# A change to a kernel

A Trainium2 kernel in raw Bass. Each change is traced through the code before it is run; then its result is given, and at the end why.

## The inputs

From the reference program:

~~~python
D_MODEL = 2048
BATCH = 1
SEQ = 256
DEPTH = 2
GRID_W = 64
CTX_LEN = 256
HEAD_DIM = 128
BLOCK = 128
ROPE_THETA = 10000.0
EPS = 1e-6
NEG_INF = -1e30
A_HEADS = 8
A_KV_HEADS = 2
A_GROUP = A_HEADS // A_KV_HEADS
WINDOW = 128
A_WIDTH = A_HEADS * HEAD_DIM
A_KV = A_KV_HEADS * HEAD_DIM
B_WIDTH = 1024
HYENA_ORDER = 2
HYENA_BANDS = 16
HYENA_EMB = 1 + 2 * HYENA_BANDS
HYENA_HID = 64
SHORT_CONV = 3
DECAY_TARGET = 1e-2
DECAY_MAX = abs(math.log(DECAY_TARGET)) / 0.3
DECAY_MIN = abs(math.log(DECAY_TARGET)) / 1.5
C_HEADS = 8
C_KV_HEADS = 2
C_GROUP = C_HEADS // C_KV_HEADS
C_WIDTH = C_HEADS * HEAD_DIM
C_KV = C_KV_HEADS * HEAD_DIM
M_HEADS = 8
Q_LORA = 512
KV_LORA = 256
NOPE_DIM = 128
ROPE_DIM = 64
V_DIM = 128
QK_DIM = NOPE_DIM + ROPE_DIM
M_WIDTH = M_HEADS * V_DIM
BRANCH = A_WIDTH + B_WIDTH
EVEN_SPLIT = (A_WIDTH, A_KV, A_KV, 3 * B_WIDTH, BRANCH)
ODD_SPLIT = (C_WIDTH, C_KV, C_KV, Q_LORA, KV_LORA, ROPE_DIM, BRANCH)
EVEN_IN = sum(EVEN_SPLIT)
~~~

The reference program's inputs, by name, type and shape:

~~~text
x: float32 [1, 256, 2048]
c: float32 [1, 2048]
ctx: float32 [1, 256, 2048]
c_ctx: float32 [2048]
ada_w: float32 [2, 2048, 6144]
ada_b: float32 [2, 6144]
norm_g: float32 [2, 2048]
w_out: float32 [2, 2048, 2048]
ev_w_in: float32 [1, 2048, 6656]
ev_qn_g: float32 [1, 128]
ev_kn_g: float32 [1, 128]
ev_sink: float32 [1, 8]
ev_conv_w: float32 [1, 3, 3072]
ev_conv_b: float32 [1, 3072]
hy_w1: float32 [1, 33, 64]
hy_b1: float32 [1, 64]
hy_f1: float32 [1, 64]
hy_w2: float32 [1, 64, 64]
hy_b2: float32 [1, 64]
hy_f2: float32 [1, 64]
hy_w3: float32 [1, 64, 4096]
hy_bias: float32 [1, 2, 1024]
od_w_in: float32 [1, 2048, 4416]
od_qn_g: float32 [1, 128]
od_kn_g: float32 [1, 128]
od_cq_g: float32 [1, 512]
od_ckv_g: float32 [1, 256]
od_wuq: float32 [1, 512, 1536]
od_wukv: float32 [1, 256, 2048]
od_mq_g: float32 [1, 192]
od_mk_g: float32 [1, 192]
~~~

## The kernel

This version passes the check below. Parts that the changes do not touch are left out, as marked.

~~~python
from contextlib import ExitStack
import numpy as np
import concourse.bass as bass
from concourse import mybir
ACT = mybir.ActivationFunctionType
ALU = mybir.AluOpType
AX = mybir.AxisListType
F32 = mybir.dt.float32
F32R = mybir.dt.float32r
P = 128
D = 2048
SEQ = 256
CTX = 256
T = SEQ + CTX
KT = D // P
HD = 128
# ... lines 17 to 23 left out
SCALE_H = float(HD) ** -0.5
SCALE_M = float(192) ** -0.5
# ... lines 26 to 67 left out
def shape_constants():
# ... lines 69 to 71 left out
    batch = np.zeros((P, 240), f32)
    batch[:, 112:128] = 1.0
    pick = np.zeros((P, 8, P), f32)
# ... lines 75 to 78 left out
    blocks64 = np.zeros((P, P), f32)
# ... lines 80 to 127 left out
def sbuf_map(nc):
    b = Plan()
    base = 16512
    at = {}
    for region, size in (("U", 65536), ("HL", 32768), ("RAW", 16384), ("EX", 8192), ("ADA", 24576), ("S", 47104), ("C", 13824),
                         ("V", 4352)):
        at[region] = base
        base += size
    assert base <= 229368
    def put(name, region, offset, shape, dt=F32):
        t = nc.alloc_sbuf_tensor_at(name, shape, dt, offset=at[region] + offset)
        return t
    K = 1024
# ... lines 141 to 148 left out
    b.cols = put("cols", "V", 0, [P, 280])
# ... lines 150 to 154 left out
    b.small = put("small", "V", 2208, [P, 4])
# ... lines 156 to 228 left out
    b.kn = put("kn", "S", 0, [P, HEADS, T])
    b.ckv = put("ckv", "S", 0, [P, 2, T])
    b.kgqa = put("kgqa", "S", 4 * K, [P, KV, T])
    b.krpre = put("krpre", "S", 8 * K, [P, T])
    b.vpre1 = put("vpre1", "S", 10 * K, [P, KV, T])
    b.vmla = put("vmla", "S", 16 * K, [P, 4, 1024])
    b.qr = put("qr", "S", 32 * K, [P, 4, 256])
    b.kr = put("kr", "S", 36 * K, [P, T])
    b.qrx = put("qrx", "S", 38 * K, [P, 4, P])
    b.prob1 = put("prob1", "S", 40 * K, [P, 2, T])
    b.rs1 = put("rs1", "S", 44 * K, [P, T])
    b.silu = put("silu", "S", 44 * K, [P, 2, 256])
    b.silu0 = put("silu0", "U", 60 * K, [P, 2, 256])
    b.qo = put("qo", "ADA", 0, [P, 16, 256])
    b.ckvh = put("ckvh", "ADA", 16 * K, [P, 2, T], F32R)
    b.ckvl = put("ckvl", "ADA", 20 * K, [P, 2, T], F32R)
    b.probT1 = put("probT1", "EX", 0, [P, 4, 256])
    b.sq1 = put("sq1", "EX", 4 * K, [P, 2, T])
# ... lines 247 to 252 stand in the diff
    views = {}
    for name, width in (("ident", P), ("ones", P), ("batch", 256), ("pick", 8 * P), ("swap128", P), ("swap64", P),
                    ("blocks64", P), ("ch", 256), ("sh", 256), ("cr", 256), ("sr", 256), ("mask", 512)):
        views[name] = b.core[:, at_col:at_col + width]
        at_col += width
    b.ident, b.ones, b.batch = views["ident"], views["ones"], views["batch"]
    b.pick = views["pick"].rearrange("p (j m) -> p j m", j=8)
    b.swap128, b.swap64, b.blocks64 = views["swap128"], views["swap64"], views["blocks64"]
# ... lines 261 to 263 left out
COL = {"ada_b": 0, "norm_g": 96, "conv_w": 128, "conv_b": 200, "ev_qn": 224, "ev_kn": 225, "od_qn": 226,
# ... lines 265 to 275 left out
def ada_piece(nc, dve, b, s, p):
# ... lines 277 to 285 left out
    else:
        dve.wait_ge(s.ada_lat, p if both else sum(16 for c in range(chunk) if ada_both(c)))
# ... lines 288 to 310 left out
def ada_fold(nc, dve, b, s, chunk):
    dve.wait_ge(s.ada_used, KT * (chunk + 1))
    if ada_both(chunk):
        dve.wait_ge(s.ada_lat, sum(16 for c in range(chunk + 1) if ada_both(c)))
# ... lines 315 to 318 left out
        last = nc.vector.tensor_reduce(b.ada_part[:, v, :], acc[:, v, :].rearrange("p (n i) -> p n i", i=32), AX.X, ALU.add,
                                       apply_transpose=True)
        last.then_inc(s.ada_folded, 1)
def ada_folds(chunk):
    return sum(2 if ada_both(c) else 1 for c in range(chunk + 1))
# ... lines 324 to 328 left out
        last = nc.tensor.matmul(bank[32 * c:32 * c + 32, 0:8 * vecs].rearrange("p (v j) -> p v j", v=vecs),
                                b.quads[:], part[:, c], start=True, stop=True)
    last.then_inc(s.ada_summed, 1)
def ada_store(nc, dve, b, s, bank, chunk):
# ... lines 333 to 335 left out
    bias = b.cols[:, COL["ada_b"] + 48 * layer + 8 * n:COL["ada_b"] + 48 * layer + 8 * n + 8]
    nc.vector.tensor_tensor(
        b.ada[:, layer, 0:vecs, 8 * n:8 * n + 8], bank[:, 0:8 * vecs].rearrange("p (v j) -> p v j", v=vecs),
        bias.unsqueeze(1).to_broadcast([P, vecs, 8]), ALU.add).then_inc(s.ada_stored, 1)
# ... lines 340 to 363 left out
def start_block(nc, blk, b, s, ps, g):
    @blk.sync
    def _(sp):
# ... lines 367 to 369 left out
        for p in range(ADA_PIECES):
# ... lines 371 to 374 left out
            if p == 2:
                sp.dma_start(b.lag[:], g.lag.rearrange("p (a c) -> p a c", a=2)).then_inc(s.core_in, 16)
                sp.dma_start(b.sink[:], g.ev_sink.to_broadcast((P, HEADS))).then_inc(s.core_in, 16)
# ... lines 378 to 385 left out
    def _(pool):
        for o in range(2):
            for side in range(2):
                pool.dma_start(b.w3[o][64 * side:64 * side + 64, :],
                               g.hy_w3[0, :, 2048 * o + BW * side:2048 * o + BW * side + BW]).then_inc(s.flt_in, 16)
# ... lines 391 to 407 left out
    def _(pe):
# ... lines 409 to 411 left out
        nc.tensor.transpose(ps[6][:, 238:278], b.rows[0:40, 2, :], b.ident[0:40, 0:40]).then_inc(s.colsT, 1)
# ... lines 413 to 514 left out
    def _(act):
        a = nc.scalar
        act.wait_ge(s.condt_in, 1)
        a.activation(b.condt[:], b.cols[:, 238:270], ACT.Tanh, scale=0.5).then_inc(s.curved, 1)
# ... lines 519 to 521 left out
        for side in range(2):
            a.activation(b.mlp2[64 * side:64 * side + 64, :], b.mlp0[:], ACT.Sin).then_inc(s.curved, 1)
        def keep_spectra(f, parts):
            for m in parts:
# ... lines 526 to 528 left out
                a.activation(b.kstage[:, f % 2, m, :], ps[2 + m // 2 if m % 2 else 4 + m // 2], ACT.Copy).then_inc(
                    s.k_scaled, 1)
        def shift(j):
            act.wait_ge(s.ada_stored, 3 * (j + 1))
            for k in range(4 * j, 4 * j + 4):
# ... lines 534 to 537 left out
                for v in range(2):
                    a.activation(b.nu[:, k % 2, 256 * v:256 * v + 256], b.hT[:, k, 256 * v:256 * v + 256], ACT.Identity,
                                 scale=b.gain[:, v, k:k + 1], bias=b.ada[:, 0, v, k:k + 1]).then_inc(s.norm_shifted, 1)
        for tick in range(ADA_PIECES):
# ... lines 542 to 550 left out
            if filter_stage(tick) is not None:
                f, stage = filter_stage(tick)
                if stage == 1:
                    act.wait_ge(s.flt_sum, 2 * f + 1)
                    a.activation(b.sabs[:], ps[4], ACT.Copy).then_inc(s.row_kept, 1)
                if stage == 3:
                    keep_spectra(f, (1, 3))
            if tick == SQUARE_TICK + 2:
                act.wait_ge(s.x_summed, KT)
                a.activation(b.sqrow[:], ps[1], ACT.Copy).then_inc(s.row_kept, 1)
            if tick == SQUARE_TICK + 3:
                act.wait_ge(s.norm_summed, 1)
                a.activation(b.nrs[:, 0:4], ps[1][:, 0:4], ACT.Sqrt, scale=1.0 / D, bias=b.small[:, 0:1]).then_inc(
                    s.norm_root, 1)
            if tick % 4 == 3:
# ... lines 566 to 569 left out
                a.activation(b.arow[:, grp % 2], ps[7], ACT.Copy).then_inc(s.row_kept, 1)
            if tick in (SQUARE_TICK, SQUARE_TICK + 1):
                act.wait_ge(s.x_in, 64)
                for k in range(8 * (tick - SQUARE_TICK), 8 * (tick - SQUARE_TICK) + 8):
                    if k >= 8:
                        act.wait_ge(s.x_summed, k - 7)
                    a.activation(b.xsq[k % 8 // 4][:, k % 4, :], b.hT[:, k, :], ACT.Square).then_inc(s.x_squared, 1)
# ... lines 577 to 583 left out
    def _(dve):
# ... lines 585 to 650 left out
        def modulation(grp):
            j, shifts = divmod(grp, 2)
            dve.wait_ge(s.ada_summed, grp + 1)
            at = 4 * j if shifts else KT + 4 * j
# ... lines 655 to 707 left out
def norm_block(nc, blk, b, s, ps, g, t):
# ... lines 709 to 746 left out
    def _(act):
# ... lines 748 to 754 left out
        for k in range(KT):
# ... lines 756 to 759 left out
            for v in range(2):
                nc.scalar.activation(b.nu[:, k % 2, 256 * v:256 * v + 256], b.ntmp[:, k % 4, 256 * v:256 * v + 256],
                                     ACT.Identity, scale=b.gain[:, v, k:k + 1],
                                     bias=b.ada[:, 1, v, k:k + 1]).then_inc(s.norm_shifted, 1)
# ... lines 764 to 786 left out
def load_raw(sp, b, s, t, src, shape):
    if t >= 2:
        sp.wait_ge(s.lo_done, t - 1)
    width = shape[0] * shape[1]
# ... lines 791 to 796 left out
def split_high(nc, act, b, s, t, width=D):
    act.wait_ge(s.raw_landed[t % 2], 16 * (t // 2 + 1))
    if t >= 2:
        act.wait_ge(s.proj_done, t - 1)
    if width == D // 2:
        nc.scalar.activation(halves(b.wh[:, t % 2, :]), twice(b.raw[:, t % 2, 0:width]), ACT.Copy).then_inc(s.hi_done, 1)
        return
    nc.scalar.activation(b.wh[:, t % 2, 0:width], b.raw[:, t % 2, 0:width], ACT.Copy).then_inc(s.hi_done, 1)
def split_low(nc, dve, b, s, t, width=D):
# ... lines 806 to 821 left out
def product(nc, pe, b, s, t, bank, first=0, count=2, ready=None):
# ... lines 823 to 842 left out
        last = nc.tensor.matmul(out, wl[:, k, :], b.xh[:, seg, k, :], start=False, stop=(k == KT - 1))
# ... lines 844 to 875 left out
def layer0_block(nc, blk, b, s, banks, ps, g):
    t0 = 0
# ... lines 878 to 949 left out
    def _(pe):
# ... lines 951 to 1009 left out
        def scores(u):
# ... lines 1011 to 1018 left out
            for q in range(2):
                at = 256 * part + P * q
                lhs = b.qk[kv][:, 1 + head, at:at + P]
# ... lines 1022 to 1094 left out
    def _(act):
        a = nc.scalar
        def drain(i):
            kind, col = l0_tile(i)
            bank = ps[i % 2]
            act.wait_ge(s.proj_done, t0 + i + 1)
            if kind == "conv":
# ... lines 1102 to 1108 left out
                a.activation((b.cz, b.cx1, b.cx2)[r // 2][:, r % 2, :], bank, ACT.Identity,
                             scale=b.cols[:, COL["conv_w"] + 24 + tile:COL["conv_w"] + 25 + tile],
                             bias=b.cols[:, COL["conv_b"] + tile:COL["conv_b"] + tile + 1]).then_inc(s.conv_mid, 1)
# ... lines 1112 to 1155 left out
        def exps(u):
# ... lines 1157 to 1163 left out
            for q in range(2):
                at = 4 * (n // 2) + 2 * (n % 2) + q
                a.activation(b.prob[:, q, 0:keys], ps[2 + q][:, 0:keys], ACT.Exp, bias=b.nb[:, q:q + 1],
                             scale=b.qscale[:, kv, at:at + 1], accum_out=b.rowsum[:, q:q + 1]).then_inc(s.exped, 1)
            a.activation(b.es[:], b.nb[:], ACT.Exp, bias=b.sink[:, head:head + 1]).then_inc(s.es_ready, 1)
        def copy_probT(u):
# ... lines 1170 to 1172 left out
            half = 1 + (u % 2 == 0)
            a.activation(b.probT[:, 0:2 * half, :], banks[:, 4:4 + half, :].rearrange("p b (k t) -> p (b k) t", k=2),
                         ACT.Copy).then_inc(s.probT_ready, 1)
        for i in range(L0_TILES):
# ... lines 1177 to 1196 left out
            if 0 <= kv < KV and r == 7:
# ... lines 1198 to 1200 left out
                a.activation(b.rq[:], ps[4].rearrange("p (c j w) -> p j c w", c=4, j=4)[:, :, :, 0], ACT.Sqrt,
                             scale=1.0 / HD, bias=b.small[:, 0:1]).then_inc(s.rs_step, 1)
# ... lines 1203 to 1207 left out
    def _(dve):
        v = nc.vector
        def drain(i):
            kind, col = l0_tile(i)
            bank = ps[i % 2]
            if kind == "conv":
# ... lines 1214 to 1218 left out
                v.scalar_tensor_tensor(out=buf[:, :, 1:256], in0=view2(bank)[:, :, 0:255], scalar=b.cols[:, w:w + 1],
                                       in1=buf[:, :, 1:256], op0=ALU.mult, op1=ALU.add).then_inc(s.conv_tap, 1)
                dve.wait_ge(s.conv_tap, i + 1)
                w += 48
                v.scalar_tensor_tensor(out=buf[:, :, 0:255], in0=view2(bank)[:, :, 1:256], scalar=b.cols[:, w:w + 1],
                                       in1=buf[:, :, 0:255], op0=ALU.mult, op1=ALU.add).then_inc(s.drained_dve, 1)
# ... lines 1225 to 1241 left out
        def spectra(f):
# ... lines 1243 to 1249 left out
            for pair, (kc, ks) in enumerate(((0, 1), (2, 3))):
                cos, sin = view2(ps[2 + 2 * pair]), view2(ps[3 + 2 * pair])
                dve.wait_ge(s.spectrum, 4 * f + 2 * pair + 2)
                v.tensor_tensor(b.spec[:, 2 * pair], cos, K(kc), ALU.mult).then_inc(s.spec_mul, 1)
# ... lines 1254 to 1256 left out
                v.tensor_tensor(b.spec[:, 2 * pair + 1], sin, K(kc), ALU.mult).then_inc(s.spec_mul, 1)
# ... lines 1258 to 1260 left out
        def mix(f):
            grp, o = f // 2, f % 2
            for c in range(2):
# ... lines 1264 to 1274 left out
                v.tensor_tensor(view2(out)[:, :, 0:P], even, b.odd[:, c], ALU.add).then_inc(s.joined, 1)
# ... lines 1276 to 1280 left out
        def rope(kv, j):
# ... lines 1282 to 1293 left out
            v.tensor_tensor(lat, lat, swapped, ALU.add).then_inc(s.roped, 1)
        def scale_key(kv):
            dve.wait_ge(s.rs_step, 3 * kv + 1)
            v.reciprocal(b.rs[:], b.rs[:]).then_inc(s.rs_ready, 1)
# ... lines 1298 to 1300 left out
        def query_scales(kv):
            rq = b.rq[:].rearrange("p j c -> p (j c)")
            dve.wait_ge(s.rs_step, 3 * kv + 3)
            v.reciprocal(rq, rq).then_inc(s.rs_ready, 1)
# ... lines 1305 to 1317 left out
        def softmax(u):
# ... lines 1319 to 1321 left out
            v.tensor_reduce(b.mx[:], banks[:, 2:4, 0:keys], AX.X, ALU.max).then_inc(s.mx_ready, 1)
# ... lines 1323 to 1326 left out
            for q in range(2):
                at = 4 * (n // 2) + 2 * (n % 2) + q
# ... lines 1329 to 1332 left out
            v.tensor_tensor(b.den[:], b.rowsum[:], b.es[:], ALU.add).then_inc(s.den_ready, 1)
# ... lines 1334 to 1336 left out
            v.reciprocal(b.rden[:], b.den[:]).then_inc(s.rden_ready, 1)
# ... lines 1338 to 1417 left out
def out_block(nc, blk, b, s, banks, ps, g, layer, t0):
    segs = 2 - layer
    width = 256 * segs
    done = lambda count: 2 * KT * layer + count
    @blk.sync
    def _(sp):
        def h_load(j):
            if j >= 2:
                sp.wait_ge(s.out_added, done(segs * (j - 1)))
            sp.dma_start(b.hres[:, j % 2, 0:width], (g.hT, g.hres_d)[layer][:, j, 0:width]).then_inc(
# ... lines 1428 to 1463 left out
    def _(pe):
# ... lines 1465 to 1473 left out
        for i in range(OUT_TILES):
# ... lines 1475 to 1478 left out
            elif layer:
                pe.wait_ge(s.odd_drained, len(FILLS))
# ... lines 1481 to 1487 left out
    def _(act):
        def copy_out(grp):
# ... lines 1490 to 1492 left out
            for r in range(2):
                nc.scalar.activation(b.otok[:, grp % 2, r, :], ps[2 + 2 * (grp % 2) + r], ACT.Copy).then_inc(
                    s.out_copied, 1)
        if layer == 0:
            for k in range(KT):
                act.wait_ge(s.out_o_in[k % ORING], 16 * (k // ORING + 1))
                nc.scalar.activation(b.xh[:, :, k, :], b.orow[:, k % ORING, :].rearrange("p (v t) -> p v t", v=2),
                                     ACT.Copy).then_inc(s.out_o_high, 1)
# ... lines 1501 to 1508 left out
    def _(dve):
# ... lines 1510 to 1514 left out
        for i in range(OUT_TILES):
# ... lines 1516 to 1519 left out
            dve.wait_ge(s.proj_done, t0 + i + 1)
            dve.wait_ge(s.out_res_in[i % 2], 16 * (i // 2 + 1 + KT // 2 * layer))
            for v in range(segs):
                cols = slice(256 * v, 256 * v + 256)
                nc.vector.scalar_tensor_tensor(out=b.hT[:, i, cols], in0=ps[i % 2][:, cols],
                                               scalar=b.ada[:, layer, v, 32 + i:33 + i], in1=b.hres[:, i % 2, cols],
                                               op0=ALU.mult, op1=ALU.add).then_inc(s.out_added, 1)
            if layer == 0:
                for p in out_pieces(i):
# ... lines 1529 to 1539 stand in the diff
        return [("ckv", i, T)]
    if i == 2:
        return [("kr", 0, T)]
    if i < 5:
        return [("k", i - 3, T)]
    if i < 7:
        return [("v", i - 5, T)]
    if i < 15:
# ... lines 1548 to 1564 stand in the diff
    return 0 <= m < len(FILLS) and FILLS[m][0] in kinds
def count_fills(m, kinds):
    return sum(f[0] in kinds for f in FILLS[:max(m + 1, 0)])
def closes_norm(m):
    if not fill_is(m, NORMED):
        return False
    return (FILLS[m][1] + 1) % GROUPED.get(FILLS[m][0], 1) == 0
def count_norms(m):
# ... lines 1573 to 1580 stand in the diff
    return [m for m in range(len(FILLS)) if fill_is(m, ROTATED) and swap_step(m) == step]
def swaps_before(step):
# ... lines 1583 to 1596 stand in the diff
    if kind == "kr":
        return g.od_kr.rearrange("p (k n) -> p k n", k=KT), (KT, 64)
    tile = {"ckv": 16, "k": 8, "v": 10, "q": 0, "cq": 12, "gate": 18}[kind] + n
    return g.od_tiles[tile].rearrange("p (k n) -> p k n", k=KT), (KT, P)
def l1_place(b, kind, n):
    if kind == "vm":
        return b.vmla[:, n % 4, 512 * (n // 4):512 * (n // 4) + 512]
    if kind == "kr":
# ... lines 1605 to 1611 stand in the diff
    rotated = wuq[0, :, 192 * n:192 * n + 384].rearrange("(k p) (h n) -> p k h n", p=P, h=2)[:, :, :, P:192]
    for h in range(2):
        sp.dma_start(dst[:, :, 2 * P + 64 * h:2 * P + 64 * h + 64], rotated[:, :, h, :]).then_inc(
            s.rotated_in[2 * (t % 2) + h], 16)
    sp.dma_start(dst[:, :, 0:P], src[:, :, 0, :]).then_inc(s.pair_in[t % 2], 16)
    sp.dma_start(dst[:, :, P:2 * P], src[:, :, 1, :]).then_inc(s.raw_landed[t % 2], 16)
def layer1_block(nc, blk, b, s, banks, ps, g, t0):
    width = lambda i: D if i == L1_TILES else l1_weights(g, i)[1][0] * l1_weights(g, i)[1][1]
    @blk.sync
    def _(sp):
        for i in range(L1_TILES):
# ... lines 1623 to 1625 left out
            if shape[0] == 4:
                load_pair(sp, b, s, t0 + i, src, g.od_wuq, l1_slot(i)[0][1])
            else:
                load_raw(sp, b, s, t0 + i, src, shape)
        for i in range(2):
            load_raw(sp, b, s, t0 + L1_TILES + i, out_weights(g, 1, i), (KT, P))
    @blk.tensor
    def _(pe):
        def fill(i, m):
            kind, n, _ = FILLS[m]
            t = t0 + i
# ... lines 1637 to 1657 stand in the diff
                pe.wait_ge(s.cq_low, 4)
                w = [x[:, t % 2, 0:1536].rearrange("p (k n) -> p k n", k=4) for x in (b.wh, b.wl)]
                for c, (wp, xp) in enumerate(((0, b.cqh), (0, b.cql), (1, b.cqh))):
                    for k in range(4):
                        if kind == "qn":
                            lhs = w[wp][:, k, P * (n % 2):P * (n % 2) + P]
                        else:
                            lhs = w[wp][:, k, 2 * P:3 * P]
                        ins = nc.tensor.matmul(bank[:, 0:256], lhs, xp[:, k, :], start=(c == 0 and k == 0),
                                               stop=(c == 2 and k == 3))
            else:
                product(nc, pe, b, s, t, bank, count=FILLS[m][2] // 256)
                return
            ins.then_inc(s.proj_done if m == FIRST_FILL[i + 1] - 1 else s.odd_filled, 1)
        def sums(m):
            kind, n, width = FILLS[m]
            first = n % GROUPED.get(kind, 1) == 0
            pe.wait_ge(s.odd_drained, m + 1)
            if first:
# ... lines 1677 to 1696 stand in the diff
            pe.wait_ge(s.odd_root, count_norms(swap_step(m) - 1 - hurried(m)))
            if count_fills(m - 1, ROTATED):
                pe.wait_ge(s.odd_swap_used, count_fills(m - 1, ROTATED))
            nc.tensor.matmul(ps[7][:, 0:256], b.swap64 if kind in ("kr", "qr") else b.swap128,
                             l1_place(b, kind, n)[:, 0:256], start=True, stop=True).then_inc(s.odd_swap, 1)
        def v_transposes(kv):
            for t in range(4):
                last = nc.tensor.transpose(ps[4 + kv][:, t * P:(t + 1) * P], b.vpre1[:, kv, t * P:(t + 1) * P],
                                           b.ident)
            last.then_inc(s.odd_vT, 1)
        def scores(u):
            if u < 8:
                pe.wait_ge(s.odd_roped, count_fills(fill_number("q", u), ROTATED))
            else:
# ... lines 1711 to 1716 stand in the diff
                rows = slice(P * r, P * r + P)
                if u < 8:
                    last = nc.tensor.matmul(ps[2 + r], b.qo[:, u, rows], b.kgqa[:, u // GROUP, :], start=True,
                                            stop=True)
                else:
                    nc.tensor.matmul(ps[2 + r], b.qo[:, u, rows], b.kn[:, u - 8, :], start=True, stop=False)
            if u >= 8:
                pair, head = divmod(u - 8, 2)
                for r in range(2):
                    half = slice(64 * r, 64 * r + 64)
                    q = b.qr[half, pair, P * r:P * r + P] if r == head else b.qrx[half, pair, :]
                    last = nc.tensor.matmul(ps[2 + r], q, b.kr[half, :], start=False, stop=True)
            last.then_inc(s.odd_scored, 1)
        def prob_transposes(u):
            pe.wait_ge(s.odd_prob, 2 * (u + 1))
            if u > 0:
                pe.wait_ge(s.odd_probT, u)
            pe.wait_ge(s.odd_vtok, 2)
            for r in range(2):
                for k in range(4):
                    last = nc.tensor.transpose(ps[4 + k // 2][:, (k % 2) * 256 + r * P:(k % 2) * 256 + (r + 1) * P],
                                               b.prob1[:, r, k * P:(k + 1) * P], b.ident)
            last.then_inc(s.odd_turned, 1)
        def outputs(u):
            pe.wait_ge(s.odd_probT, u + 1)
            if u > 0:
                pe.wait_ge(s.odd_out, u)
            for k in range(4):
                v = b.vgqa[:, u // GROUP, k, :] if u < 8 else b.vmla[:, k, HD * (u - 8):HD * (u - 8) + HD]
                last = nc.tensor.matmul(ps[6][:, 0:256], v, b.probT1[:, k, :], start=(k == 0), stop=(k == 3))
            last.then_inc(s.odd_pv, 1)
        for i in range(L1_TILES):
# ... lines 1749 to 1756 stand in the diff
                if fill_is(m - 1, NORMED):
                    sums(m - 1)
            if i == 6:
                pe.wait_ge(s.odd_drained, 7)
                v_transposes(0)
                v_transposes(1)
            if l1_unit(i - 2) is not None:
                outputs(l1_unit(i - 2))
            if l1_unit(i - 1) is not None:
# ... lines 1766 to 1773 stand in the diff
    @blk.scalar
    def _(act):
        a = nc.scalar
        act.wait_ge(s.h_out, 16)
        act.wait_ge(s.norm_scaled, 2 * KT)
        def drain(m):
            kind, n, width = FILLS[m]
            bank = ps[m % 2][:, 0:width]
            i = [m < end for end in FIRST_FILL[1:]].index(True)
            if m == FIRST_FILL[i + 1] - 1:
                act.wait_ge(s.proj_done, t0 + i + 1)
            else:
                act.wait_ge(s.odd_filled, m + 1 - i)
            if kind == "gate":
                if n == 8:
                    act.wait_ge(s.odd_normed, count_fills(m, NORMED))
                if n > 0:
                    act.wait_ge(s.odd_silu, n)
                silu = b.silu0 if n < 8 else b.silu
# ... lines 1793 to 1803 stand in the diff
            a.activation(l1_place(b, kind, n), bank, ACT.Copy).then_inc(s.odd_kept, 1)
            q = count_fills(m, NORMED) - 1
# ... lines 1806 to 1811 stand in the diff
            if count_norms(m) > 1:
                tiles = GROUPED.get(kind, 1)
                act.wait_ge(s.odd_normed, count_fills(m, NORMED) - tiles)
            a.activation(b.rs1[:, 0:width], ps[7][:, 0:width], ACT.Sqrt, scale=1.0 / MEAN.get(kind, 128),
                         bias=b.small[:, 0:1]).then_inc(s.odd_root, 1)
        def exps(u):
# ... lines 1818 to 1821 left out
            for r in range(2):
                a.activation(b.prob1[:, r, :], ps[2 + r], ACT.Exp, bias=b.nb[:, r:r + 1],
                             scale=SCALE_H if u < 8 else SCALE_M, accum_out=b.rowsum[:, r:r + 1]).then_inc(
                                 s.odd_exped, 1)
        def copy_probT(u):
# ... lines 1827 to 1829 left out
            a.activation(b.probT1[:], banks[:, 4:6, :].rearrange("p b (k t) -> p (b k) t", k=2),
                         ACT.Copy).then_inc(s.odd_probT, 1)
        def keep_output(u):
            act.wait_ge(s.odd_pv, u + 1)
            a.activation(b.qo[:, u, :], ps[6][:, 0:256], ACT.Copy).then_inc(s.odd_out, 1)
        def cross(pair):
            act.wait_ge(s.odd_roped, count_fills(fill_number("qr", pair), ROTATED))
            for r in range(2):
                here, there = slice(64 * r, 64 * r + 64), slice(64 - 64 * r, 128 - 64 * r)
                a.activation(b.qrx[here, pair, :], b.qr[there, pair, P * r:P * r + P], ACT.Copy).then_inc(s.odd_crossed, 1)
        def gated_high(n):
            act.wait_ge(s.odd_silu, n + 1)
            a.activation(b.xh[:, 1, n, :], b.qo[:, n, :], ACT.Copy).then_inc(s.odd_o_high, 1)
        for i in range(L1_TILES):
            if width(i + 1) == 1536:
                half = sum(width(j) == 1536 and (j - i - 1) % 2 == 0 for j in range(i + 1))
                act.wait_ge(s.pair_in[(t0 + i + 1) % 2], 16 * (1 + half))
                for h in range(2):
                    act.wait_ge(s.rotated_in[2 * ((t0 + i + 1) % 2) + h], 16 * (1 + half))
            if i > 1:
                split_high(nc, act, b, s, t0 + i + 1, width(i + 1))
            for m in range(FIRST_FILL[i], FIRST_FILL[i + 1]):
                gate_slot = FILLS[m][0] == "gate"
                if gate_slot and closes_norm(m - 1):
                    root(m - 1)
# ... lines 1855 to 1860 stand in the diff
                        act.wait_ge(s.odd_normed, count_fills(m - 2, NORMED))
                        if kind == "ckv":
                            a.activation(b.ckvh[:, k, :], b.ckv[:, k, :], ACT.Copy).then_inc(s.ckv_high, 1)
                        else:
                            a.activation(b.cqh[:, k, :], b.cq[:, k, :], ACT.Copy).then_inc(s.cq_high, 1)
                if fill_is(m - 3, ("kr",)):
                    act.wait_ge(s.odd_roped, 1)
                    a.activation(b.kr[:], b.krpre[:], ACT.Copy).then_inc(s.odd_kr, 1)
            if i == 6:
                for kv in range(KV):
                    act.wait_ge(s.odd_vT, kv + 1)
                    a.activation(b.vgqa[:, kv], ps[4 + kv].rearrange("p (t d) -> p t d", t=4), ACT.Copy).then_inc(
                        s.odd_vtok, 1)
            if l1_unit(i - 2) is not None:
                keep_output(l1_unit(i - 2))
            if l1_unit(i - 1) is not None:
                copy_probT(l1_unit(i - 1))
            if l1_unit(i) is not None:
# ... lines 1879 to 1884 stand in the diff
        gated_high(KT - 1)
    @blk.vector
    def _(dve):
        v = nc.vector
        def normalise(m):
            kind, n, width = FILLS[m]
            tiles = GROUPED.get(kind, 1)
            gain = {"ckv": "ckv", "cq": "cq", "kr": "mk_r", "k": "od_kn", "q": "od_qn", "qn": "mq_n",
# ... lines 1893 to 1900 stand in the diff
                x = l1_place(b, kind, n - tiles + 1 + k)
# ... lines 1902 to 1913 stand in the diff
            cos, sin = (b.cr, b.sr) if kind in ("kr", "qr") else (b.ch, b.sh)
            r = count_fills(m, ROTATED)
            dve.wait_ge(s.odd_swap, r)
            if r > 1:
                dve.wait_ge(s.odd_roped, r - 1)
            v.tensor_tensor(b.rope1[:], ps[7][:, 0:256], sin, ALU.mult).then_inc(s.odd_swap_used, 1)
            v.tensor_tensor(x, x, cos, ALU.mult).then_inc(s.odd_cos, 1)
            dve.wait_ge(s.odd_swap_used, r)
            dve.wait_ge(s.odd_cos, r)
            v.tensor_tensor(x, x, b.rope1[:], ALU.add).then_inc(s.odd_roped, 1)
        def softmax(u):
            dve.wait_ge(s.odd_scored, u + 1)
            v.tensor_reduce(b.mx[:], banks[:, 2:4, :], AX.X, ALU.max).then_inc(s.odd_mx, 1)
# ... lines 1927 to 1929 left out
            v.reciprocal(b.rden[:], b.rowsum[:]).then_inc(s.odd_rden, 1)
# ... lines 1931 to 1934 left out
        def gate(n):
            dve.wait_ge(s.odd_tanhed, n + 1)
            dve.wait_ge(s.odd_drained, fill_number("gate", n) + 1)
            dve.wait_ge(s.odd_out, n + 1)
            silu = b.silu0 if n < 8 else b.silu
            v.scalar_tensor_tensor(out=silu[:, 0, :], in0=silu[:, 0, :], scalar=1.0, in1=silu[:, 1, :],
                                   op0=ALU.add, op1=ALU.mult).then_inc(s.odd_twice, 1)
            dve.wait_ge(s.odd_twice, n + 1)
            v.scalar_tensor_tensor(out=b.qo[:, n, :], in0=silu[:, 0, :], scalar=0.5, in1=b.qo[:, n, :],
                                   op0=ALU.mult, op1=ALU.mult).then_inc(s.odd_silu, 1)
        def gated_low(n):
            dve.wait_ge(s.odd_o_high, n + 1)
            v.tensor_tensor(b.xl[:, 1, n, :], b.qo[:, n, :], b.xh[:, 1, n, :].bitcast(F32), ALU.subtract).then_inc(
                s.odd_o_low, 1)
        for i in range(L1_TILES):
# ... lines 1950 to 1957 stand in the diff
                if closes_norm(m - 1):
                    normalise(m - 1)
                if fill_is(m - 2, ("ckv", "cq")) and closes_norm(m - 2):
                    for k in range(2 if FILLS[m - 2][0] == "ckv" else 4):
                        if FILLS[m - 2][0] == "ckv":
                            dve.wait_ge(s.ckv_high, k + 1)
                            v.tensor_tensor(b.ckvl[:, k, :], b.ckv[:, k, :], b.ckvh[:, k, :].bitcast(F32),
                                            ALU.subtract).then_inc(s.ckv_low, 1)
                        else:
                            dve.wait_ge(s.cq_high, k + 1)
                            v.tensor_tensor(b.cql[:, k, :], b.cq[:, k, :], b.cqh[:, k, :].bitcast(F32),
                                            ALU.subtract).then_inc(s.cq_low, 1)
            if l1_unit(i) is not None:
                softmax(l1_unit(i))
            if l1_gate(i) is not None:
# ... lines 1973 to 1980 stand in the diff
        gated_low(KT - 1)
def semaphores(nc, ctx):
    s = Plan()
    def sem(name):
        return ctx.enter_context(nc.semaphore(name))
# ... lines 1986 to 2003 left out
    s.cq_low = sem("cq_low")
# ... lines 2005 to 2048 left out
    s.odd_drained = sem("odd_drained")
    s.odd_exped = sem("odd_exped")
    s.odd_filled = sem("odd_filled")
    s.odd_kept = sem("odd_kept")
    s.odd_kept_half = sem("odd_kept_half")
    s.odd_kr = sem("odd_kr")
    s.odd_mx = sem("odd_mx")
    s.odd_nb = sem("odd_nb")
    s.odd_normed = sem("odd_normed")
# ... lines 2058 to 2064 stand in the diff
    s.odd_rden = sem("odd_rden")
    s.odd_root = sem("odd_root")
    s.odd_roped = sem("odd_roped")
    s.odd_rstd = sem("odd_rstd")
# ... lines 2069 to 2072 left out
    s.odd_swap_used = sem("odd_swap_used")
# ... lines 2074 to 2150 left out
        ps = [banks[:, i, :] for i in range(8)]
# ... lines 2152 to 2185 left out
~~~

## The check

Each version is built for the chip and then run in the instruction-level simulator with its race detector on. The run must end, and the outputs must be finite and agree with the reference within bounds. A version can fail by a data race, a semaphore race, a deadlock, NaN or inf, wrong values, a read of memory that it has not written, or a refusal by the build. The simulator fills memory that was never written with NaN and refuses most reads of bytes that still belong to an earlier tile.

## Change 1, to the kernel above

~~~diff
--- before.py
+++ after.py
@@ -247,6 +247,10 @@
     b.rope1 = put("rope1", "V", 2560, [P, 256])
     b.vgqa = put("vgqa", "U", 16 * K, [P, KV, 4, HD])
     b.cq = put("cq", "U", 20 * K, [P, 4, 256])
+    b.ktok = [put(f"ktok{t}", "U", at * K, [P, 512]) for t, at in enumerate((22, 54, 56, 58))]
+    b.sqk = put("sqk", "U", 62 * K, [P, 512])
+    b.kss = put("kss", "V", 2432, [P, 16])
+    b.krk = put("krk", "V", 2496, [P, 16])
     b.cqh = put("cqh", "U", 24 * K, [P, 4, 256], F32R)
     b.cql = put("cql", "U", 28 * K, [P, 4, 256], F32R)
     at_col = 0
@@ -1529,11 +1533,11 @@
                     ada_piece(nc, dve, b, s, p)
 L1_TILES = 41
 T1 = OUT0 + OUT_TILES
-MLA0 = 19
-NORMED = ("ckv", "kr", "k", "q", "cq", "kn", "qn", "qr")
-PICK_LAG = 6
+MLA_AT = {19: ("k", 0), 21: ("k", 1), 24: ("q", 0), 26: ("q", 1), 28: ("q", 2), 30: ("q", 3)}
+KEY_TURN = {20: 0, 22: 1}
+NORMED = ("ckv", "kr", "k", "q", "cq", "qn", "qr")
 ROTATED = ("kr", "k", "q", "qr")
-GROUPED = {"ckv": 2, "cq": 4, "kn": 4}
+GROUPED = {"ckv": 2, "cq": 4}
 MEAN = {"ckv": 256, "cq": 512, "kr": 64, "qr": 64}
 def l1_slot(i):
     if i < 2:
@@ -1548,17 +1552,16 @@
         return [("q", i - 7, 256)]
     if i < 19:
         return [("cq", i - 15, 256)]
-    if i < MLA0 + 12 and (i - MLA0) % 2 == 0:
-        half, r = divmod((i - MLA0) // 2, 3)
-        if r == 0:
-            return [("kn", 4 * half + n, T) for n in range(4)] + [("vm", 4 * half + n, T) for n in range(4)]
-        pair = 2 * half + r - 1
-        return [("qn", 2 * pair, 256), ("qn", 2 * pair + 1, 256), ("qr", pair, 256)]
+    if i in MLA_AT:
+        side, n = MLA_AT[i]
+        if side == "k":
+            return [("kt", 4 * n + t, T) for t in range(4)] + [("vm", 4 * n + t, T) for t in range(4)]
+        return [("qn", 2 * n, 256), ("qn", 2 * n + 1, 256), ("qr", n, 256)]
     return [("gate", l1_gate(i), 256)]
 def l1_gate(i):
-    if i >= MLA0 + 12:
-        return i - MLA0 - 6 if i < L1_TILES else None
-    return (i - MLA0) // 2 if i > MLA0 and (i - MLA0) % 2 else None
+    if i < min(MLA_AT) or i in MLA_AT or i >= L1_TILES:
+        return None
+    return i - min(MLA_AT) - sum(at < i for at in MLA_AT)
 FILLS = [f for i in range(L1_TILES) for f in l1_slot(i)]
 FIRST_FILL = [sum(len(l1_slot(j)) for j in range(i)) for i in range(L1_TILES + 1)]
 def fill_is(m, kinds):
@@ -1573,8 +1576,6 @@
     return sum(closes_norm(j) for j in range(m + 1))
 def swap_step(m):
     return m + (1 if FILLS[m][0] == "qr" else 2)
-def group_end(m):
-    return fill_is(m, ("kn",)) and FILLS[m][1] % 4 == 3
 def hurried(m):
     return FILLS[m][:2] == ("q", HEADS - 1)
 def rotated_at(step):
@@ -1583,14 +1584,14 @@
     return sum(fill_is(m, ROTATED) and swap_step(m) < step + hurried(m) for m in range(len(FILLS)))
 def fill_number(kind, index):
     return [f[:2] for f in FILLS].index((kind, index))
-MLA_SLOTS = (24, 25, 26, 28, 30, 32, 34, 36)
+MLA_SLOTS = (27, 28, 29, 30, 31, 33, 35, 36)
 def l1_unit(i):
     if 10 <= i < 18:
         return i - 10
     return 8 + MLA_SLOTS.index(i) if i in MLA_SLOTS else None
 def l1_weights(g, i):
     kind, n, _ = l1_slot(i)[0]
-    if kind == "kn":
+    if kind == "kt":
         return g.od_wukv[0, :, 256 * n:256 * n + 1024].rearrange("(k p) n -> p k n", p=P), (2, 1024)
     if kind == "qn":
         return g.od_wuq[0, :, 192 * n:192 * n + 384].rearrange("(k p) (h n) -> p k h n", p=P, h=2)[:, :, :, 0:P], (4, 384)
@@ -1605,7 +1606,7 @@
         return b.krpre[:]
     if kind == "qn":
         return b.qo[:, 8 + n, :]
-    return {"ckv": b.ckv, "k": b.kgqa, "v": b.vpre1, "q": b.qo, "cq": b.cq, "kn": b.kn, "qr": b.qr}[kind][:, n, :]
+    return {"ckv": b.ckv, "k": b.kgqa, "v": b.vpre1, "q": b.qo, "cq": b.cq, "qr": b.qr}[kind][:, n, :]
 def load_pair(sp, b, s, t, src, wuq, n):
     sp.wait_ge(s.lo_done, t - 1)
     dst = b.raw[:, t % 2, 0:1536].rearrange("p (k n) -> p k n", k=4)
@@ -1637,21 +1638,19 @@
             bank = ps[m % 2]
             if m >= 2:
                 pe.wait_ge(s.odd_drained, m - 1)
-            if kind in ("kn", "vm", "qn", "qr"):
+            if kind in ("kt", "vm", "qn", "qr"):
                 pe.wait_ge(s.hi_done, t + 1)
                 pe.wait_ge(s.lo_done, t + 1)
-            if kind in ("kn", "vm"):
+            if kind in ("kt", "vm"):
                 pe.wait_ge(s.ckv_high, 2)
                 pe.wait_ge(s.ckv_low, 2)
                 w = [x[:, t % 2, :].rearrange("p (k n) -> p k n", k=2) for x in (b.wh, b.wl)]
                 for c, (wp, xp) in enumerate(((0, b.ckvh), (0, b.ckvl), (1, b.ckvh))):
                     for k in range(2):
-                        if kind == "kn":
-                            lhs, rhs, out = w[wp][:, k, 256 * (n % 4):256 * (n % 4) + P], xp[:, k, :], bank
-                        else:
-                            lhs = xp[:, k, P * (n % 4):P * (n % 4) + P]
-                            rhs = w[wp][:, k, :].rearrange("p (h c) -> p h c", h=4)[:, :, P:2 * P]
-                            out = bank.rearrange("p (h c) -> p h c", h=4)
+                        lhs = xp[:, k, P * (n % 4):P * (n % 4) + P]
+                        side = slice(0, P) if kind == "kt" else slice(P, 2 * P)
+                        rhs = w[wp][:, k, :].rearrange("p (h c) -> p h c", h=4)[:, :, side]
+                        out = bank.rearrange("p (h c) -> p h c", h=4)
                         ins = nc.tensor.matmul(out, lhs, rhs, start=(c == 0 and k == 0), stop=(c == 2 and k == 1))
             elif kind in ("qn", "qr"):
                 pe.wait_ge(s.cq_high, 4)
@@ -1677,20 +1676,25 @@
                 pe.wait_ge(s.odd_root, count_norms(m - 1))
                 if swaps_before(m + 1):
                     pe.wait_ge(s.odd_swap_used, swaps_before(m + 1))
-                if count_fills(m - 1, ("kn",)):
-                    last = max(j for j in range(m) if fill_is(j, ("kn",)))
-                    pe.wait_ge(s.odd_normed, count_fills(last, NORMED))
-            lhs = {"kr": b.blocks64, "qr": b.blocks64, "kn": b.batch[:, 112 - 16 * (n % 4):240 - 16 * (n % 4)]}
+                if kind == "qn":
+                    pe.wait_ge(s.odd_kread, 10)
+            lhs = {"kr": b.blocks64, "qr": b.blocks64}
             nc.tensor.matmul(ps[7][:, 0:width], lhs.get(kind, b.ones),
                              b.sq1[:, (count_fills(m, NORMED) - 1) % 2, 0:width], start=first,
                              stop=closes_norm(m)).then_inc(s.odd_sums, 1)
-        def pick(m):
-            n = FILLS[m][1]
-            last = m + 3 - n % 4
-            pe.wait_ge(s.odd_rstd, count_norms(last))
-            if n % 4:
-                pe.wait_ge(s.odd_normed, count_fills(m - 1, NORMED))
-            nc.tensor.matmul(ps[7], b.pick[:, n % 4, :], b.rs1[:], start=True, stop=True).then_inc(s.odd_pick, 1)
+        def turn_keys(half):
+            if half == 0:
+                pe.wait_ge(s.odd_out, 8)
+                pe.wait_ge(s.odd_probT, 8)
+                pe.wait_ge(s.odd_root, count_norms(FIRST_FILL[min(MLA_AT)] - 1))
+                pe.wait_ge(s.odd_swap_used, swaps_before(FIRST_FILL[min(MLA_AT)]))
+            else:
+                pe.wait_ge(s.odd_kread, 6)
+            for t in range(4):
+                pe.wait_ge(s.odd_kmade, 9 * half + 6 + t)
+                for h in range(4):
+                    last = nc.tensor.transpose(ps[4 + t][:, P * h:P * h + P], b.ktok[t][:, P * h:P * h + P], b.ident)
+                last.then_inc(s.odd_kturned, 1)
         def swap(m):
             kind, n, _ = FILLS[m]
             pe.wait_ge(s.odd_normed, count_fills(m, NORMED))
@@ -1711,6 +1715,7 @@
                 pe.wait_ge(s.odd_roped, count_fills(fill_number("qr", (u - 8) // 2), ROTATED))
                 pe.wait_ge(s.odd_crossed, 2 * ((u - 8) // 2 + 1))
                 pe.wait_ge(s.odd_kr, 1)
+                pe.wait_ge(s.odd_kread, 10)
             if u > 0:
                 pe.wait_ge(s.odd_exped, 2 * u)
             for r in range(2):
@@ -1749,8 +1754,6 @@
             for m in range(FIRST_FILL[i], FIRST_FILL[i + 1]):
                 if m > 1:
                     fill(i, m)
-                if fill_is(m - PICK_LAG, ("kn",)) and not group_end(m - PICK_LAG):
-                    pick(m - PICK_LAG)
                 for r in rotated_at(m):
                     if hurried(r):
                         swap(r)
@@ -1766,8 +1769,8 @@
                 prob_transposes(l1_unit(i - 1))
             if l1_unit(i) is not None:
                 scores(l1_unit(i))
-            if group_end(FIRST_FILL[i + 1] - PICK_LAG):
-                pick(FIRST_FILL[i + 1] - PICK_LAG)
+            if i in KEY_TURN:
+                turn_keys(KEY_TURN[i])
             for m in rotated_at(FIRST_FILL[i]):
                 if not hurried(m):
                     swap(m)
@@ -1793,11 +1796,21 @@
                 a.activation(silu[:, 0, :], bank, ACT.Tanh, scale=0.5).then_inc(s.odd_tanhed, 1)
                 a.activation(silu[:, 1, :], bank, ACT.Copy).then_inc(s.odd_drained, 1)
                 return
-            if (kind, n) == ("kn", 0):
+            if (kind, n) == ("kt", 0):
                 act.wait_ge(s.ckv_low, 2)
                 act.wait_ge(s.odd_kr, 1)
                 act.wait_ge(s.odd_vT, 2)
                 act.wait_ge(s.odd_scored, 8)
+            if kind == "kt":
+                half, t = divmod(n, 4)
+                act.wait_ge(s.cq_low, 4)
+                if half:
+                    act.wait_ge(s.odd_kturned, t + 1)
+                a.activation(b.ktok[t][:], bank, ACT.Copy).then_inc(s.odd_kcopied, 1)
+                if n:
+                    act.wait_ge(s.odd_kmade, 9 * half + t if t else 4)
+                a.activation(b.sqk[:], bank, ACT.Square).then_inc(s.odd_drained, 1)
+                return
             if kind not in NORMED:
                 a.activation(l1_place(b, kind, n), bank, ACT.Copy).then_inc(s.odd_drained, 1)
                 return
@@ -1806,6 +1819,15 @@
             if q >= 2:
                 act.wait_ge(s.odd_sums, q - 1)
             a.activation(b.sq1[:, q % 2, 0:width], bank, ACT.Square).then_inc(s.odd_drained, 1)
+        def key_roots(half):
+            act.wait_ge(s.odd_kmade, 9 * half + 4)
+            a.activation(b.krk[:], b.kss[:], ACT.Sqrt, scale=1.0 / 128, bias=b.small[:, 0:1]).then_inc(s.odd_kread, 1)
+        def keep_keys(half):
+            for t in range(4):
+                act.wait_ge(s.odd_kturned, 4 * half + t + 1)
+                a.activation(b.kn[:, 4 * half:4 * half + 4, P * t:P * t + P],
+                             ps[4 + t].rearrange("p (h t) -> p h t", h=4), ACT.Copy,
+                             scale=b.cols[:, COL["mk_n"]:COL["mk_n"] + 1]).then_inc(s.odd_kread, 1)
         def root(m):
             kind, n, width = FILLS[m]
             act.wait_ge(s.odd_sums, count_fills(m, NORMED))
@@ -1855,6 +1877,8 @@
                 drain(m)
                 if not gate_slot and closes_norm(m - 1):
                     root(m - 1)
+                if fill_is(m - 2, ("kt",)) and FILLS[m - 2][1] % 4 == 3:
+                    key_roots(FILLS[m - 2][1] // 4)
                 if fill_is(m - 2, ("ckv", "cq")) and closes_norm(m - 2):
                     kind = FILLS[m - 2][0]
                     for k in range(2 if kind == "ckv" else 4):
@@ -1879,6 +1903,8 @@
                 exps(l1_unit(i))
             if l1_gate(i - 1) is not None:
                 gated_high(l1_gate(i - 1))
+            if i - 1 in KEY_TURN:
+                keep_keys(KEY_TURN[i - 1])
             for m in rotated_at(FIRST_FILL[i - 1]) if i else ():
                 if fill_is(m, ("qr",)):
                     cross(FILLS[m][1])
@@ -1893,8 +1919,6 @@
                     "qr": "mq_r"}.get(kind)
             dve.wait_ge(s.odd_root, count_norms(m))
             v.reciprocal(b.rs1[:, 0:width], b.rs1[:, 0:width]).then_inc(s.odd_rstd, 1)
-            if kind == "kn":
-                return
             dve.wait_ge(s.odd_rstd, count_norms(m))
             dve.wait_ge(s.odd_kept, count_fills(m, NORMED))
             for k in range(tiles):
@@ -1902,12 +1926,22 @@
                 col = COL[gain] + (k if tiles > 1 else 0)
                 v.scalar_tensor_tensor(out=x, in0=x, scalar=b.cols[:, col:col + 1], in1=b.rs1[:, 0:width],
                                        op0=ALU.mult, op1=ALU.mult).then_inc(s.odd_normed, 1)
-        def scale_kn(m):
-            n = FILLS[m][1]
-            dve.wait_ge(s.odd_pick, n + 1)
-            dve.wait_ge(s.odd_kept, count_fills(m, NORMED))
-            v.scalar_tensor_tensor(out=b.kn[:, n, :], in0=b.kn[:, n, :], scalar=b.cols[:, COL["mk_n"]:COL["mk_n"] + 1],
-                                   in1=ps[7], op0=ALU.mult, op1=ALU.mult).then_inc(s.odd_normed, 1)
+        def key_squares(m):
+            half, t = divmod(FILLS[m][1], 4)
+            dve.wait_ge(s.odd_drained, m + 1)
+            if half and t == 0:
+                dve.wait_ge(s.odd_kread, 1)
+            v.tensor_reduce(b.kss[:, 4 * t:4 * t + 4], b.sqk[:].rearrange("p (h c) -> p h c", h=4), AX.X,
+                            ALU.add).then_inc(s.odd_kmade, 1)
+        def scale_keys(half):
+            dve.wait_ge(s.odd_kread, (1, 2)[half])
+            v.reciprocal(b.krk[:], b.krk[:]).then_inc(s.odd_kmade, 1)
+            dve.wait_ge(s.odd_kmade, 9 * half + 5)
+            dve.wait_ge(s.odd_kcopied, 4 * half + 4)
+            for t in range(4):
+                x = b.ktok[t][:].rearrange("p (h c) -> p h c", h=4)
+                v.tensor_tensor(x, x, b.krk[:, 4 * t:4 * t + 4].unsqueeze(2).to_broadcast([P, 4, P]),
+                                ALU.mult).then_inc(s.odd_kmade, 1)
         def rotate(m):
             kind, n, _ = FILLS[m]
             x = l1_place(b, kind, n)[:, 0:256]
@@ -1950,8 +1984,10 @@
             if i > 1:
                 split_low(nc, dve, b, s, t0 + i + 1, width(i + 1))
             for m in range(FIRST_FILL[i], FIRST_FILL[i + 1]):
-                if fill_is(m - PICK_LAG, ("kn",)) and not group_end(m - PICK_LAG):
-                    scale_kn(m - PICK_LAG)
+                if fill_is(m - 1, ("kt",)):
+                    key_squares(m - 1)
+                if fill_is(m - 3, ("kt",)) and FILLS[m - 3][1] % 4 == 3:
+                    scale_keys(FILLS[m - 3][1] // 4)
                 for r in rotated_at(m):
                     if hurried(r):
                         rotate(r)
@@ -1973,8 +2009,6 @@
                 gate(l1_gate(i))
             if l1_gate(i - 1) is not None:
                 gated_low(l1_gate(i - 1))
-            if group_end(FIRST_FILL[i + 1] - PICK_LAG):
-                scale_kn(FIRST_FILL[i + 1] - PICK_LAG)
             for m in rotated_at(FIRST_FILL[i]):
                 if not hurried(m):
                     rotate(m)
@@ -2058,7 +2092,10 @@
     s.odd_o_high = sem("odd_o_high")
     s.odd_o_low = sem("odd_o_low")
     s.odd_out = sem("odd_out")
-    s.odd_pick = sem("odd_pick")
+    s.odd_kcopied = sem("odd_kcopied")
+    s.odd_kmade = sem("odd_kmade")
+    s.odd_kread = sem("odd_kread")
+    s.odd_kturned = sem("odd_kturned")
     s.odd_prob = sem("odd_prob")
     s.odd_probT = sem("odd_probT")
     s.odd_pv = sem("odd_pv")
~~~

### Trace

1. Hunks in order.
   - `sbuf_map`: `ktok` 0..3 at U+22, 54, 56 and 58 KiB, `sqk` at U+62 KiB, `kss` and `krk` at V+2432 and V+2496.
   - Schedule: `MLA_AT`, `KEY_TURN`; "kn" leaves `NORMED` and `GROUPED`; `l1_slot`, `l1_gate`, `MLA_SLOTS`, `l1_weights` and `l1_place` follow.
   - PE: `fill` makes token-major keys ("kt"); `sums` loses the kn wait and gains `odd_kread` 10; `pick` becomes `turn_keys` on ps[4..7]; `scores` waits `odd_kread` 10.
   - ACT: `drain` gains a "kt" arm; `key_roots` and `keep_keys` are new.
   - DVE: `scale_kn` becomes `key_squares` and `scale_keys`.
   - Semaphores: `odd_pick` goes; `odd_kcopied`, `odd_kmade`, `odd_kread` and `odd_kturned` come.

2. Space. Each `ktok` is 512*4 = 2048 bytes. `ktok[0]` covers U 22..24 KiB, the upper half of `cq` (20..24 KiB), that is cq tiles 2 and 3. `ktok[1..3]` cover 54..60 KiB, `silu0` 60..62 and `sqk` 62..64, so U ends exactly at 65536. `kss` covers V 2432..2496, `krk` 2496..2560, and `rope1` starts at 2560. The new buffers fit their regions; the V lines between 2208 and 2432 are left out.

3. Slots and fills. For i = 0..18 each slot has one fill, so m = i: ckv at 0 and 1, kr at 2, k at 3 and 4, v at 5 and 6, q at 7..14, cq at 15..18. Slot 19 is `MLA_AT[19] = ("k", 0)`: kt 0..3 at m = 19..22 and vm 0..3 at m = 23..26. Slot 20 is gate 0 at m = 27. Slot 21 has kt 4..7 at 28..31 and vm 4..7 at 32..35. Gates: i=22 gives 22-19-2 = 1, i=23 gives 2, i=31 gives 31-19-6 = 6, and i=40 gives 15. All 16 gates appear once, so this arithmetic closes.

4. `odd_kmade` count. Half 0: four squares (1..4), reciprocal (5), four scalings (6..9). Half 1: 10..13, 14, 15..18. `key_roots` waits 4 or 13, `scale_keys` waits 5 or 14, `turn_keys` waits 6..9 or 15..18. All agree with 9 per half.

5. `odd_kread` count. `key_roots(1)` runs inside slot 21, at m = 33, while `keep_keys(0)` runs at the end of slot 21 (`i - 1 in KEY_TURN`). The order is therefore root 0 = 1, root 1 = 2, keep 0 = 3..6, keep 1 = 7..10. That matches `(1, 2)[half]`, the wait for 6 and the wait for 10, so the counts hold.

6. Operands. `turn_keys` transposes [128,128] fp32 blocks into one bank, 4*128 columns = 512 fp32, which is legal. `keep_keys` reads PSUM on ScalarE with a [P,1] scale. `scale_keys` runs on SBUF on VectorE. The kt matmuls write 512 columns from a stationary operand of 128 columns. No refusal shows.

7. The overlap of `ktok[0]` with cq 2 and 3: what orders the copy after the last reading of `cq`? In `drain`, kind "kt": `act.wait_ge(s.cq_low, 4)` comes before `a.activation(b.ktok[t][:], bank, ACT.Copy)`. `cq_low` is raised by the DVE subtraction that reads `b.cq` and `b.cqh`, so at 4 every cq tile has been read. The race closes, but the wait now needs its own producer traced.

8. Can `cq_low` reach 4 while ACT stands in that wait? The first kt drain is `drain(19)`, n = 0, with no condition on t around the wait.
   The producer chain on DVE, at m with `fill_is(m - 2, ("ckv", "cq")) and closes_norm(m - 2)`, is `dve.wait_ge(s.cq_high, k + 1)` and then the subtraction with `.then_inc(s.cq_low, 1)`. The group closes at cq 3, since (3+1) % 4 == 0, that is m - 2 = 18 and so m = 20.
   `cq_high` is raised by ACT: `a.activation(b.cqh[:, k, :], b.cq[:, k, :], ACT.Copy).then_inc(s.cq_high, 1)`, under the same condition, also at m = 20, and after `drain(m)` in the loop body. Thus the four copies stand on the ACT queue behind `drain(19)` and `drain(20)`.

9. Could an earlier trip raise `cq_high`? The condition at m = 17, 18 or 19 asks about fills 15, 16 and 17 (cq 0, 1, 2): (n+1) % 4 is 1, 2 and 3, so none closes. At m = 2 and 3 the asked fills are ckv, which raises `ckv_high`. No printed line raises `cq_high` or `cq_low` before m = 20.

10. The normalisation is caught as well. `root(18)` is called at m = 19 by `if not gate_slot and closes_norm(m - 1): root(m - 1)`, after `drain(19)`. `gate_slot` is false for kt, so the early call is not taken. `normalise(18)` on DVE needs `odd_root` from it, and the cqh copies wait for `odd_normed` of fill 18. So the awaited data depend on two ACT pieces behind the wait.

11. Could ACT pass over the waiting instruction? The Trainium skill's TensorE page states that the ScalarE queue is strict FIFO and that only TensorE pulls LDWEIGHTS ahead. Nothing behind `cq_low >= 4` on ACT runs. The engines then stop: ACT in `drain(19)`; DVE at m = 19 in `normalise(18)`, waiting on `odd_root`; PE soon waits on `odd_drained`, which the kt drain raises only later. That is a closed cycle: ACT waits for DVE, DVE for ACT.

12. Did the previous code avoid this? The old kn drain waited on `ckv_low`, `odd_kr`, `odd_vT` and `odd_scored`, none of which lies behind it; cq was waited for only by the qn/qr fills on PE, later. The new wait is what closes the cycle.

13. Does anything fail earlier? Slots 0..18 keep their fills, groups and buffers; units 0..7 keep slots 10..17; the `odd_kread` waits apply only to u >= 8 and to qn. `ktok`, `sqk`, `kss` and `krk` are not touched before m = 19. No race appears ahead of the stop.

14. Weighing. The counts in steps 4 and 5 and the layout in step 2 hold. Step 8 is certain on every schedule, since it rests on program order in one FIFO queue. The forecast is a run that stops at the first kt drain.

Verdict before the run: it deadlocks (chance of passing: 3 in 100).

### Result

The version deadlocked.

~~~text
DeadlockException: Deadlock detected!
simulate(): machine quiescent with 8 timeline(s) still parked — deadlock:
  Core 0: ACT waits for DVE, DVE waits for ACT.
  Core 0: ACT is stuck at I-12016 (Activation, kernel.py:1809): cq_low (Sem124) is 0 and must be >= 4. DVE I-12715 (TensorTensor, kernel.py:2004) would add 1, but comes 7 instructions after I-12705, where DVE is stuck; 3 more instructions would add to it.
  Core 0: DVE is stuck at I-12705 (Reciprocal, kernel.py:1921): odd_root (Sem191) is 12 and must be >= 13. ACT I-12020 (Activation, kernel.py:1837) would add 1, but comes 4 instructions after I-12016, where ACT is stuck; 12 more instructions would add to it.
  Core 0: PE is stuck at I-10260 (EventSemaphore, just before kernel.py:1654): odd_drained (Sem171) is 19 and must be >= 20. ACT I-12017 (Activation, kernel.py:1812) would add 1, but comes 1 instruction after I-12016, where ACT is stuck; 43 more instructions would add to it.
  Core 0: SP is stuck at I-9047 (DMACopy, kernel.py:796): lo_done (Sem152) is 89 and must be >= 90. DVE I-12737 (TensorTensor, kernel.py:815) would add 1, but comes 20 instructions after I-12705, where DVE is stuck; 35 more instructions would add to it.
  Core 0: PL is stuck at I-14208 (EventSemaphore, just after kernel.py:723): barrier_Pool_Activation_PE_DVE_SP_gather (Sem96) is 0 and must be >= 4. ACT I-14199 (Drain, just after kernel.py:1498) would add 1, but comes 319 instructions after I-12016, where ACT is stuc
~~~

## Trying a fix

Step 8 found it: `cq_low` at 0 of 4 is ACT's line, `odd_root` at 12 of 13 DVE's. The repair gives the `cq` bytes to the last token tile and waits only there, at fill 22, behind the copies of m = 20.

~~~diff
--- before.py
+++ after.py
@@ -248,5 +248,5 @@
     b.vgqa = put("vgqa", "U", 16 * K, [P, KV, 4, HD])
     b.cq = put("cq", "U", 20 * K, [P, 4, 256])
-    b.ktok = [put(f"ktok{t}", "U", at * K, [P, 512]) for t, at in enumerate((22, 54, 56, 58))]
+    b.ktok = [put(f"ktok{t}", "U", at * K, [P, 512]) for t, at in enumerate((54, 56, 58, 22))]
     b.sqk = put("sqk", "U", 62 * K, [P, 512])
     b.kss = put("kss", "V", 2432, [P, 16])
@@ -1804,5 +1804,6 @@
             if kind == "kt":
                 half, t = divmod(n, 4)
-                act.wait_ge(s.cq_low, 4)
+                if t == 3:
+                    act.wait_ge(s.cq_low, 4)
                 if half:
                     act.wait_ge(s.odd_kturned, t + 1)
~~~

Fills 19 to 21 now drain without `cq_low`. ACT passes `root(18)` and the `cqh` copies at m = 20, and DVE raises `cq_low` at its own m = 20, needing nothing past `drain(20)`. The overlapping tile is still guarded, and the space total is unchanged. The later counts 9 per half and `odd_kread` 10 recount cleanly. The remaining risk is a left-out buffer under `kss`, `krk` or U 54 to 64 KiB, or a race the stop hid. Chance of passing: 80 in 100.

The patched version passed the check.

The patched version passed; it was not run on a chip. The patch cures the fault and gives up no part of the change. "waits only there, at fill 22" is false: `if t == 3` also holds at fill 31, where `cq_low` is already 4. "needing nothing past `drain(20)`" is false too: DVE needs the four `cqh` copies that ACT issues after `drain(20)`, yet before `drain(21)`. The two hunks were not tested apart.

## Why change 1 failed

The rule, from the code and the message: a wait may not stand ahead of work on its own queue that its producer needs. The Trainium skill's hang page names unsatisfiable semaphore waits among the causes of a hang, so a chip should hang too; not run. Before the change the key drains wrote `b.kn` in S, away from `cq` in U, so they needed no wait on `cq_low`.

The trace in hindsight. The trace's forecast was right, and steps 8 to 11 decided it.

Step 12 is false in "cq was waited for only by the qn/qr fills on PE": DVE also has `dve.wait_ge(s.cq_high, k + 1)`. Step 13 is false in "the `odd_kread` waits apply only to u >= 8 and to qn": `key_squares`, `scale_keys` and `turn_keys` wait on it too, all after fill 19, so the finding stands.

Step 2 left V 2224 to 2432, past the printed `b.small`, unseen, and did not ask what the left-out lines place in U 54 to 64 KiB. The stop at fill 19 left the counts of steps 4 and 5 untried in the failing version; the patched version kept them and ran to the end.

To carry over. When a change adds a semaphore wait on an in-order engine, follow the increments that the wait needs back and check that nothing they depend on, directly or through another engine, is issued behind the wait on the same engine.
